# A change to a kernel

A Trainium2 kernel in Tile. Each change is traced through the code before it is run; then its result is given, and at the end why.

## The inputs

From the reference program:

~~~python
D_MODEL = 1024
BATCH = 1
SEQ = 1024
DEPTH = 1
GRID_W = 64
CTX_LEN = 256
N_FOURIER_GROUPS = 4
FOURIER_GROUP_W = 128
FOURIER_W = N_FOURIER_GROUPS * FOURIER_GROUP_W
N_HEADS = 8
QK_NOPE = 64
QK_ROPE = 32
HEAD_QK = QK_NOPE + QK_ROPE
V_DIM = 64
Q_LORA = 256
KV_LORA = 128
MLA_W = N_HEADS * V_DIM
N_BRANCH = 2
D_FF = 4 * D_MODEL
D_IN = FOURIER_W + Q_LORA + KV_LORA + QK_ROPE + N_BRANCH * D_MODEL
ROPE_THETA = 10000.0
Q_BLOCK = 128
EPS = 1e-6
DEPTH_2 = 2
N_MEM = 256
D_MAIN = D_MODEL
N_POOL_GROUPS = 4
POOL_WINDOWS = (2, 4, 8, 16)
POOL_GROUP = D_MAIN // N_POOL_GROUPS
FOX_HEADS = 16
FOX_HEAD_DIM = D_MAIN // FOX_HEADS
MEM_HEADS = 4
MEM_HEAD_DIM = 128
D_MEM = MEM_HEADS * MEM_HEAD_DIM
D_MIX = D_MAIN + D_MEM
D_IN_2 = 2 * D_MIX
N_A = DEPTH_2 // 2
N_B = DEPTH_2 - N_A
ALPHA = (2 * DEPTH_2) ** 0.25
BETA = (8 * DEPTH_2) ** -0.25
LN_EPS = 1e-5
_drawn_inputs = setup_inputs
def setup_inputs(seed=0):
    out = dict(first_inputs(seed))
    for name, value in second_inputs(seed + 1).items():
        if name != "x":
            out[name + "_2"] = value
    return out
def setup_inputs(seed=0):
    import zlib
    import numpy as np
    out = dict(_drawn_inputs(seed))
    spreads = {}
    factors = {'ctx': 8.0,
     'c_ctx': 6.529,
     'norm1_g': 7.826,
     'b_gate': 8.0,
     'q_norm_g': 8.0,
     'w_qb': 3.868,
     'kv_norm_g': 8.0,
     'q_gain': 8.0,
     'k_gain': 8.0,
     'mem_2': 3.037,
     'w_mem_kv_2': 2.868,
     'pool_scale_2': 3.3}
    for name, (base, spread) in spreads.items():
        noise = np.random.default_rng([zlib.crc32(name.encode()), seed]).standard_normal(out[name].shape)
        drawn = base * np.exp(spread * noise) if base else spread * noise
        out[name] = __import__('jax').numpy.asarray(drawn.astype(out[name].dtype))
    for name, factor in factors.items():
        out[name] = (out[name] * factor).astype(out[name].dtype)
    return out
~~~

## The kernel

This version passes the check below. Parts that the changes do not touch are left out, as marked.

~~~python
import math
from collections import deque
from contextlib import ExitStack
import numpy as np
import concourse.bass as bass
import concourse.tile as tile
from concourse import mybir
from concourse._compat import with_exitstack
F32 = mybir.dt.float32
F32R = mybir.dt.float32r
AF = mybir.ActivationFunctionType
ALU = mybir.AluOpType
AX = mybir.AxisListType
PSUM = bass.MemoryType.PSUM
DRAM = bass.MemoryType.DRAM
S = 1024
D = 1024
KD = 8
NCTX = 256
NMEM = 256
FW = 512
QL = 256
KVL = 128
RP = 32
HQ = 96
NH = 8
NK = S + NCTX
DFF = 4096
FH = 16
FD = 64
MH = 4
DMIX = 1536
KMIX = 12
WINDOWS = (2, 4, 8, 16)
ALPHA = 4.0 ** 0.25
EPS = 1e-6
LN_EPS = 1e-5
NEG = -(2.0 ** 100)
AHEAD = 2
C_RATE = 10.0
RAWB = 9
D_GATES = 2
MLA_RATE = 2.0
FOX_RATE = 3.5
PB = 5
LAST_RATE = 4.0
MEM_RATE = 12.0
QKB = 4
FOX_DELAY = 0.45
class Filler:
    def __init__(self):
        self.queue = deque()
        self.rate = 0.0
        self.owed = 0.0
    def add(self, *gens):
        self.queue.extend(gens)
    def deal(self, weight):
        self.owed += self.rate * weight
        while self.owed >= 1.0 and self.queue:
            self.owed -= 1.0
            self.one()
    def one(self):
        try:
            next(self.queue[0])
        except StopIteration:
            self.queue.popleft()
    def drain(self, until=lambda: False):
        while self.queue and not until():
            self.one()
        self.owed = 0.0
# ... lines 71 to 79 left out
):
# ... lines 81 to 85 left out
    def pool(name, bufs=1, space=None, side=None):
        kw = dict(name=name, bufs=bufs)
        if space is not None:
            kw["space"] = space
        if side is not None:
            kw["side"] = side
        if space is not DRAM:
            kw["reuse_waits"] = "tile"
        return tc.tile_pool(**kw)
    const = ctx.enter_context(pool("const"))
    wst = ctx.enter_context(ExitStack())
    wp = wst.enter_context(pool("wp"))
    ps = ctx.enter_context(pool("ps", space=PSUM))
    dr = ctx.enter_context(pool("dr", space=DRAM))
    W_RAW, W_SPL = 2, 3
    PS_S, PS_F = 3, 2
    def ps_s():
        return ps.tile([128, 512], F32, tag="s", name="ps_s", bufs=PS_S)
    def ps_f():
        return ps.tile([128, 512], F32, tag="f", name="ps_f", bufs=PS_F)
    def ps_t():
        return ps.tile([128, 512], F32, tag="t", name="ps_t", bufs=2)
    def ps_o():
        return ps.tile([128, 512], F32, tag="o", name="ps_o", bufs=1)
    def dram(name, shape, dt=F32):
        return dr.tile(list(shape), dt, name=name)
    def f(ap):
        return ap.bitcast(F32)
    def act_split(hi, lo, src):
        nc.scalar.copy(out=hi, in_=src)
        nc.vector.tensor_tensor(out=lo, in0=src, in1=f(hi), op=ALU.subtract)
    def dve_split(hi, lo, src):
        nc.vector.tensor_copy(out=hi, in_=src)
        nc.vector.tensor_tensor(out=lo, in0=src, in1=f(hi), op=ALU.subtract)
    def wload(ap, wp=wp, wide=1024, spl=None):
        p, a, b = ap.shape
        raw = wp.tile([128, wide], F32, tag="wraw", name="wraw", bufs=W_RAW)
        hi = wp.tile([128, wide], F32R, tag="whi", name="whi", bufs=spl or W_SPL)
        lo = wp.tile([128, wide], F32R, tag="wlo", name="wlo", bufs=spl or W_SPL)
        n = a * b
        nc.sync.dma_start(out=raw[:, :n].rearrange("p (a b) -> p a b", a=a), in_=ap)
        nc.scalar.copy(out=hi[:, :n], in_=raw[:, :n])
        nc.vector.tensor_tensor(out=lo[:, :n], in0=raw[:, :n], in1=f(hi[:, :n]), op=ALU.subtract)
        return (hi[:, :n].rearrange("p (a b) -> p a b", a=a), lo[:, :n].rearrange("p (a b) -> p a b", a=a))
    def wcols(w2d, c0, n, k0=0, k1=None, wp=wp):
        k1 = w2d.shape[0] // 128 if k1 is None else k1
        return wload(w2d[k0 * 128:k1 * 128, c0:c0 + n].rearrange("(k p) f -> p k f", p=128), wp)
    def mm3(o, lh, ll, rh, rl, first, last):
        nc.tensor.matmul(o, lhsT=lh, rhs=rh, start=first, stop=False)
        nc.tensor.matmul(o, lhsT=lh, rhs=rl, start=False, stop=False)
        nc.tensor.matmul(o, lhsT=ll, rhs=rh, start=False, stop=last)
    def half_of(x_, k, h, n=512):
        return x_[h][:, k, 0:n] if isinstance(x_, list) else x_[:, k, h * 512:h * 512 + n]
    def proj(w, xs, nk, n, halves=(0, 1), m0=0, m1=128, psf=ps_s):
        for h in halves:
            o = psf()
            for k in range(nk):
                mm3(o[:m1 - m0, :n], w[0][:, k, m0:m1], w[1][:, k, m0:m1],
                    half_of(xs[0], k, h, n), half_of(xs[1], k, h, n), k == 0, k == nk - 1)
            yield o
    def gproj(w, xs, nk, n, evict, halves=(0, 1)):
        for h in halves:
            o = ps_f()
            for k in range(nk):
                rh, rl = half_of(xs[0], k, h, n), half_of(xs[1], k, h, n)
                for i, (a, b) in enumerate(((w[0], rh), (w[0], rl), (w[1], rh))):
                    nc.tensor.matmul(o[:, :n], lhsT=a[:, k, :], rhs=b, start=(k == 0 and i == 0), stop=(k == nk - 1 and i == 2))
                    yield
            evict(h, o)
    def gblocks(items):
        w = items[0][0]()
        for i, (_, body) in enumerate(items):
            nxt = items[i + 1][0]() if i + 1 < len(items) else None
            yield from body(w)
            w = nxt
    filler = Filler()
    ident = const.tile([128, 128], F32, name="ident")
    nc.sync.dma_start(out=ident, in_=t_ident)
    def after(inst, other):
        tc.add_manual_dep(inst.ins, other.ins.name, mybir.DependencyInfo(mybir.DependencyClass.NoSync, mybir.DependencyReason.DATA),
                          reason="order")
    def transpose(o, i):
        return nc.tensor.transpose(o, i, ident[:i.shape[0], :i.shape[0]])
    identr = const.tile([128, 128], F32R, name="identr")
    nc.scalar.copy(out=identr, in_=ident)
    ones2 = const.tile([128, 2], F32, name="ones2")
    nc.vector.memset(ones2, 1.0)
    mhalf = const.tile([128, 16], F32, name="mhalf")
    nc.vector.memset(mhalf, -0.5)
    maskr = const.tile([128, 128], F32R, name="maskr")
    cnt = const.tile([128, 4, 16], F32, name="cnt")
    def pow_mhalf(o, i, n):
        nc.gpsimd.tensor_tensor(out=o, in0=i, in1=mhalf[:, :n], op=ALU.pow)
    cols = const.tile([128, 96], F32, name="cols")
    cols2 = const.tile([128, 43], F32, name="cols2")
    C_C, C_CC, C_N1, C_N2, C_BG, C_AB = 0, 8, 16, 24, 32, 48
    C_QN, C_KN, C_LG, C_LB, C_PS = 0, 2, 3, 19, 35
    qgb = const.tile([128, HQ], F32, name="qgb")
    kgb = const.tile([128, HQ], F32, name="kgb")
    sc2 = const.tile([128, KD, 2], F32, name="sc2")
    modc = const.tile([128, 48], F32, name="modc")
    modx = const.tile([128, 32], F32, name="modx")
    a1x = const.tile([128, KD], F32, name="a1x")
    a1c = const.tile([128, KD], F32, name="a1c")
    a2x = const.tile([128, KD], F32, name="a2x")
    xtst = ExitStack()
    xp = xtst.enter_context(pool("xt"))
    rows = xp.tile([96, 128], F32, name="rows")
    rows2 = xp.tile([43, 128], F32, name="rows2")
# ... lines 195 to 197 left out
    sg = xp.tile([128, 16], F32, name="sgc")
# ... lines 199 to 221 left out
    psch = const.tile([128, KD], F32, name="psch")
# ... lines 223 to 236 left out
    def rms_cols(pool_, src, width, eps):
        junk = pool_.tile([128, D], F32, tag="junk", name="junk", bufs=1)
        ss = pool_.tile([128, 1], F32, tag="ss", name="ss", bufs=4)
        nc.scalar.activation(out=junk[:, :width], in_=src, func=AF.Square, accum_out=ss)
        r = pool_.tile([128, 1], F32, tag="rr", name="rr", bufs=4)
        nc.vector.tensor_scalar(out=r, in0=ss, scalar1=1.0 / width, scalar2=eps, op0=ALU.mult, op1=ALU.add)
        pow_mhalf(r, r, 1)
        return r
    hst = ctx.enter_context(ExitStack())
    hp = hst.enter_context(pool("hp", side="right"))
    hx = [hp.tile([128, KD, S], F32R, name=f"hx{i}") for i in range(2)]
    cst = ExitStack()
    hcp = cst.enter_context(pool("hcp", side="right"))
    hc = [hcp.tile([128, KD, NCTX], F32R, name=f"hc{i}") for i in range(2)]
# ... lines 251 to 253 left out
    def ada_block(jb, fast):
        acc = ps_s()
        da = None
        if fast:
            da = xp.tile([128, 512], F32, tag="da", name="da", bufs=2)
        for kk in range(2):
            aw = xp.tile([128, 4, 512], F32, tag="aw", name="aw", bufs=3)
# ... lines 261 to 269 left out
        ab = cols[:, C_AB + 4 * jb:C_AB + 4 * jb + 4]
        def fin(tt, src):
            nc.vector.tensor_tensor(out=mv[:, tt, c4], in0=src, in1=ab, op=ALU.add)
            if jb >= 2:
                j0 = 4 * (jb - 2)
                nc.vector.scalar_tensor_tensor(out=a1[tt][:, j0:j0 + 4], in0=mv[:, tt, c4], scalar=1.0,
                                               in1=cols[:, C_N1 + j0:C_N1 + j0 + 4], op0=ALU.add, op1=ALU.mult)
        def rest():
            mr = xp.tile([2, 512], F32, tag="mr", name="mr", bufs=2)
            nc.vector.tensor_copy(out=mr, in_=acc[:2, :])
            t = ps_t()
            for m in range(4):
                transpose(t[:, 2 * m:2 * m + 2], mr[:, m * 128:(m + 1) * 128])
            for tt in range(1 if fast else 0, 2):
                fin(tt, t[:, 0:8].rearrange("p (m t) -> p t m", t=2)[:, tt, :])
# ... lines 285 to 291 left out
    def load_x(src, t, key):
        xt = xp.tile([128, D], F32, tag="xt", name="xt", bufs=8)
        nc.sync.dma_start(out=xt, in_=src[t * 128:(t + 1) * 128, :])
        r = rms_cols(xp, xt, D, EPS)
        nc.vector.tensor_scalar(out=xt, in0=xt, scalar1=r, scalar2=None, op0=ALU.mult)
        xts[key, t] = xt
    def modulated(key, t0, nt, dst, k, tt):
        p = ps_t()
        for t in range(nt):
            transpose(p[:, t * 128:(t + 1) * 128], xts[key, t0 + t][:, k * 128:(k + 1) * 128])
        n = nt * 128
        hf = xp.tile([128, 512], F32, tag="hf", name="hf", bufs=2)
        nc.scalar.activation(out=hf[:, :n], in_=p[:, :n], func=AF.Identity,
                             scale=a1[tt][:, k:k + 1], bias=sh1[tt][:, k:k + 1])
        (act_split if k % 2 else dve_split)(dst[0][:, k, t0 * 128:t0 * 128 + n], dst[1][:, k, t0 * 128:t0 * 128 + n], hf[:, :n])
# ... lines 307 to 329 left out
    qlt = [qt_p.tile([128, 2, S], F32R, name=f"qlt{i}") for i in range(2)]
    kvt = [qt_p.tile([128, NK], F32R, name=f"kvt{i}") for i in range(2)]
    krt = qt_p.tile([128, 10, RP], F32, name="krt")
    with pool("low") as lp:
        wl = [lp.tile([128, KD, 416], F32R, name=f"wl{i}") for i in range(2)]
        for kk in range(4):
            raw = wp.tile([128, 1024], F32, tag="wraw", name="wlr", bufs=W_RAW)[:, :832].rearrange("p (a b) -> p a b", a=2)
            nc.sync.dma_start(out=raw, in_=w_in0[kk * 256:(kk + 1) * 256, FW:FW + 416].rearrange("(k p) f -> p k f", p=128))
            act_split(wl[0][:, 2 * kk:2 * kk + 2, :], wl[1][:, 2 * kk:2 * kk + 2, :], raw)
        def low(src, nt, t0, has_q):
            c0 = 0 if has_q else QL
            n = 416 - c0
            for g in range(0, nt, 4):
                m = min(4, nt - g)
                lts = []
                for t in range(g, g + m):
# ... lines 346 to 349 left out
                    lt = lp.tile([128, 384], F32, tag="lt", name="lt", bufs=6)
# ... lines 351 to 358 left out
                for j in ((0, 1, 2) if has_q else (2,)):
# ... lines 360 to 362 left out
                    hf = lp.tile([128, 512], F32, tag="hf2", name="hf2", bufs=2)
# ... lines 364 to 375 left out
    hb = const.tile([128, 16], F32, name="hb")
    nc.vector.tensor_scalar(out=hb, in0=cols[:, C_BG:C_BG + 16], scalar1=0.5, scalar2=None, op0=ALU.mult)
    def gate_item(m):
        def evict(h, o):
            sg = gst.tile([128, 512], F32, tag="sg", name="sg", bufs=2)
            nc.scalar.activation(out=sg, in_=o, func=AF.Tanh, scale=0.5, bias=hb[:, m:m + 1])
            nc.sync.dma_start(out=d_sg[m, :, h * 512:(h + 1) * 512], in_=sg)
        return (lambda: wcols(w_in0, 928 + m * 128, 128)), (lambda w: gproj(w, hx, KD, 512, evict))
    def gates(n):
        m0 = gate_next[0]
        gate_next[0] += n
        return gblocks([gate_item(m) for m in range(m0, m0 + n)])
    with pool("qk") as qp:
        rope = qp.tile([128, 8, 2, RP], F32, name="rope")
        nc.sync.dma_start(out=rope, in_=t_rope)
        tabs = []
        for nm, gb in (("q", qgb), ("k", kgb)):
            gt = qp.tile([128, 9, HQ], F32, name=f"gt{nm}")
            st = qp.tile([128, 8, RP], F32, name=f"st{nm}")
            nc.vector.tensor_copy(out=gt, in_=gb.rearrange("p (o e) -> p o e", o=1).to_broadcast([128, 9, HQ]))
            nc.vector.tensor_tensor(out=gt[:, 0:8, 64:96], in0=gt[:, 0:8, 64:96], in1=rope[:, :, 0, :], op=ALU.mult)
            gsw = qp.tile([128, RP], F32, name=f"gsw{nm}")
# ... lines 398 to 405 left out
        krg = qp.tile([128, 10, RP], F32, name="krg")
        krt2 = qp.tile([128, 8, RP], F32, tag="rtmp", name="krt2", bufs=2)
# ... lines 408 to 416 left out
        def bch(r, n):
            return r.rearrange("p (h o) -> p h o", o=1).to_broadcast([128, NH, n])
        def normed_q(raw, r, t, mine):
# ... lines 420 to 422 left out
            tmp = qp.tile([128, NH, RP], F32, tag="rtmp", name="rtmp", bufs=2)
# ... lines 424 to 434 left out
        def behind(inst, mine):
            if newest[0] is not mine:
                after(inst, newest[0])
        def head_rstd(sq, extra):
            ss = qp.tile([128, NH], F32, tag="hss", name="hss", bufs=4)
            newest[0] = nc.vector.tensor_reduce(out=ss, in_=sq, axis=AX.X, op=ALU.add)
            if extra is not None:
                nc.vector.tensor_scalar(out=ss, in0=ss, scalar1=extra, scalar2=None, op0=ALU.add)
            nc.vector.tensor_scalar(out=ss, in0=ss, scalar1=1.0 / HQ, scalar2=EPS, op0=ALU.mult, op1=ALU.add)
            pow_mhalf(ss, ss, NH)
            return ss
        def fourier_item(m):
            def evict(h, o):
                sg = gst.tile([128, 512], F32, tag="sg", name="fts", bufs=2)
                nc.scalar.copy(out=sg, in_=o)
                nc.sync.dma_start(out=d_ft[m, :, h * 512:(h + 1) * 512], in_=sg)
            return (lambda: wcols(w_in0, m * 128, 128)), (lambda w: gproj(w, hx, KD, 512, evict))
        def emit_t(raws, dst, t0, h):
            n = len(raws) * 128
            p = ps_t()
            for i, r in enumerate(raws):
                transpose(p[:HQ, i * 128:(i + 1) * 128], r[:, h, :])
            hi = qp.tile([HQ, 512], F32R, tag="thi", name="thi", bufs=2)
            lo = qp.tile([HQ, 512], F32R, tag="tlo", name="tlo", bufs=2)
            act_split(hi[:, :n], lo[:, :n], p[:HQ, :n])
            nc.sync.dma_start(out=dst[0][h, :, t0:t0 + n], in_=f(hi[:, :n]))
            nc.sync.dma_start(out=dst[1][h, :, t0:t0 + n], in_=f(lo[:, :n]))
        wk = wload(w_kvb[0].rearrange("p (a f) -> p a f", a=1), spl=W_SPL)
        krs = qp.tile([128, 10], F32, name="krs")
        for t in range(10):
            kj = qp.tile([128, RP], F32, tag="kj", name="kj", bufs=2)
            nc.scalar.activation(out=kj, in_=krt[:, t, :], func=AF.Square, accum_out=krs[:, t:t + 1])
        def key_tile(t):
            raw = qp.tile([128, NH, HQ], F32, tag="raw", name="raw", bufs=RAWB)
            sq = qp.tile([128, NH, HQ], F32, tag="sq", name="sq", bufs=2)
            vt = qp.tile([128, NH, 128], F32R, tag="vt", name="vt", bufs=2)
# ... lines 471 to 489 left out
        def query_weights():
            for i in range(2):
                wr = wp.tile([128, 1024], F32, tag="wraw", name="wqr", bufs=W_RAW)[:, :768].rearrange("p (a b) -> p a b", a=2)
                nc.sync.dma_start(out=wr, in_=w_qb[0, :, i * 384:(i + 1) * 384].rearrange("(k p) f -> p k f", p=128))
                wq.append([qp.tile([128, 2, 384], F32R, name=f"wq{i}{j}") for j in range(2)])
                act_split(wq[i][0], wq[i][1], wr)
        def query_tile(t):
            raw = qp.tile([128, NH, HQ], F32, tag="raw", name="raw", bufs=RAWB)
            sq = qp.tile([128, NH, HQ], F32, tag="sq", name="sq", bufs=2)
# ... lines 499 to 517 left out
        tiles = [(make(t0 + i), gi) for gi, (make, _, t0, n) in enumerate(groups) for i in range(n)]
# ... lines 519 to 539 left out
    def load_head(h, qh, kh, vt):
        for i in range(2):
            nc.sync.dma_start(out=f(qh[i]), in_=d_q[i][h])
            nc.sync.dma_start(out=f(kh[i]), in_=d_k[i][h])
        nc.sync.dma_start(out=f(vt), in_=d_v[:, :, h, :])
    def head_tiles(p, b):
        return ([p.tile([HQ, S], F32R, name=f"q{b}{i}") for i in range(2)],
                [p.tile([HQ, NK], F32R, name=f"k{b}{i}") for i in range(2)],
                p.tile([128, 10, 128], F32R, name=f"v{b}"))
# ... lines 549 to 552 left out
    with pool("fou") as fp:
        cs = [fp.tile([128, 256], F32R, name=f"cs{i}") for i in range(2)]
        csr = wp.tile([128, 1024], F32, tag="wraw", name="csr", bufs=W_RAW)[:, :256]
        nc.sync.dma_start(out=csr, in_=t_cs)
        act_split(cs[0], cs[1], csr)
        tb = [fp.tile([128, 4, 1024], F32R, name=f"tb{i}") for i in range(2)]
        for j in range(4):
            tr = wp.tile([128, 1024], F32, tag="wraw", name="tr", bufs=W_RAW)
# ... lines 561 to 564 left out
        for g in range(4):
            ft = fp.tile([128, S], F32, tag="ft", name="ft", bufs=1)
            nc.sync.dma_start(out=ft, in_=d_ft[g])
            sd = fp.tile([128, 512], F32, tag="sd", name="sd", bufs=1)
            vh = fp.tile([128, 1024], F32R, tag="vh", name="vh", bufs=1)
            vl = fp.tile([128, 1024], F32R, tag="vl", name="vl", bufs=1)
            v = fp.tile([128, 1024], F32, tag="v", name="v", bufs=1)
# ... lines 572 to 577 left out
            for m in range(2):
# ... lines 579 to 583 left out
                uh = fp.tile([128, 4, 256], F32R, tag="uh", name="uh", bufs=2)
                ul = fp.tile([128, 4, 256], F32R, tag="ul", name="ul", bufs=2)
                ut = fp.tile([128, 4, 256], F32, tag="v", name="ut", bufs=1)
                d13 = fp.tile([128, 256], F32, tag="d13", name="d13", bufs=1)
# ... lines 588 to 595 left out
            fm = [fp.tile([128, S], F32R, tag=f"fm{i}", name=f"fms{i}", bufs=1) for i in range(2)]
# ... lines 597 to 607 left out
    def mem_kv(mp):
        memt = [mp.tile([128, KD, NMEM], F32R, name=f"memt{i}") for i in range(2)]
        mraw = []
        for t in range(2):
            r = wp.tile([128, D], F32, tag="wraw", name="mraw", bufs=W_RAW)
# ... lines 613 to 622 left out
        def key_item(l, h):
            def evict(_, o):
                mk = [mp.tile([128, NMEM], F32R, tag=f"mk{i}", name=f"mk{i}", bufs=2) for i in range(2)]
                act_split(mk[0], mk[1], o[:, :NMEM])
                for i in range(2):
                    nc.sync.dma_start(out=d_mk[l][i][:, h, :], in_=f(mk[i]))
            return (lambda: wcols(w_mem_kv_2[l], h * 128, 128)), (lambda w: gproj(w, memt, KD, NMEM, evict, (0,)))
        def value_items(l):
            o2 = []
            def body(kk, w):
# ... lines 633 to 641 left out
                if kk == 3:
                    for t in range(2):
                        mvt = [mp.tile([128, 512], F32R, tag=f"mv{i}", name=f"mv{i}", bufs=1) for i in range(2)]
# ... lines 645 to 653 left out
    def attention(ap_, half, passes, nkeys, scale, diag, vblk, vparts, dh, finish, pbufs=3):
# ... lines 655 to 658 left out
        def scores():
            den.append(ap_.tile([128, 4, 4], F32, tag="den", name="den", bufs=3))
            for qi in range(4):
# ... lines 662 to 665 left out
                mx = ap_.tile([128, 4], F32, tag="mx", name="mx", bufs=4)
# ... lines 667 to 679 left out
                nm = ap_.tile([128, 1], F32, tag="nm", name="nm", bufs=4)
# ... lines 681 to 688 left out
                for ci, (a, b) in enumerate(chunks):
                    if diag:
                        p = ap_.tile([128, b - a], F32, tag=f"p{i}{ci}", name="p", bufs=1)
                    else:
                        p = ap_.tile([128, b - a], F32, tag=f"p{ci}", name="p", bufs=PB + ci)
# ... lines 694 to 698 left out
        def weights_t(j):
            q0 = max(0, j - 4 * half) if diag else 0
            t = ps_t()
            for qi in range(q0, 4):
                transpose(t[:, qi * 128:(qi + 1) * 128], pts[qi][j // 4][:, j % 4 * 128:j % 4 * 128 + 128])
            hi = ap_.tile([128, 512], F32R, tag="phi", name="phi", bufs=pbufs)
            lo = ap_.tile([128, 512], F32R, tag="plo", name="plo", bufs=pbufs)
            sl = slice(q0 * 128, 512)
            act_split(hi[:, sl], lo[:, sl], t[:, sl])
            return hi, lo, sl
        def reciprocals():
            rc = ap_.tile([128, 4], F32, tag="rc", name="rc", bufs=2)
# ... lines 711 to 715 left out
            rbs = ap_.tile([128, 4, 128], F32, tag="rb", name="rb", bufs=1)
# ... lines 717 to 720 left out
            rb = ap_.tile([128, 512], F32, tag="rbt", name="rbt", bufs=2)
# ... lines 722 to 760 left out
    def fold_out(ap_, o, rb, dst_dram):
        lo = ap_.tile([64, 512], F32, tag="olo", name="olo", bufs=1)
        nc.scalar.copy(out=lo, in_=o[64:128, :])
        nc.vector.tensor_tensor(out=lo, in0=o[0:64, :], in1=lo, op=ALU.add)
        nc.vector.tensor_tensor(out=lo, in0=lo, in1=rb[0:64, :], op=ALU.mult)
        nc.sync.dma_start(out=dst_dram, in_=lo)
    with pool("mla") as ap_:
        mla_t.append(head_tiles(ap_, 1))
        def ada_cols(g):
            acc = ap_.tile([128, 512], F32, tag="acc", name="acc", bufs=1)
            for k in range(KD):
                aw = ap_.tile([128, 512], F32, tag="aw", name="aw2", bufs=2)
# ... lines 773 to 786 left out
        def both(a, b):
            for _ in a:
                next(b, None)
                yield
            for _ in b:
                pass
        def late_part():
            m0 = gate_next[0]
            def ada_all():
                for g in range(8):
                    yield from ada_cols(g)
            yield from gblocks([gate_item(m) for m in range(m0, m0 + 2)])
            yield from both(gblocks([gate_item(m) for m in range(m0 + 2, 16)]), ada_all())
            hst.close()
            with pool("memp", side="right") as mp:
                yield from mem_kv(mp)
        filler.rate = MLA_RATE
        filler.add(late_part())
        def mla_units():
            for h in range(NH):
                qh, kh, vt = mla_t[h % 2]
                def fin(half, o, rb, h=h):
                    fold_out(ap_, o, rb, d_at[h // 2, (h % 2) * 64:(h % 2) * 64 + 64, half * 512:(half + 1) * 512])
                for half in range(2):
                    if half and h + 1 < NH:
                        load_head(h + 1, *mla_t[(h + 1) % 2])
                    yield 0.0, attention(ap_, half, ((qh[0], kh[0]), (qh[0], kh[1]), (qh[1], kh[0])), NK, HQ ** -0.5, False,
                                         lambda j, vt=vt: (vt[:, j, :],), 1, 64, fin)
# ... lines 815 to 822 left out
    def tok_bcast(np_, cols4):
        rb = np_.tile([128, 4, 128], F32, tag="rb4", name="rb4", bufs=1)
        nc.vector.tensor_copy(out=rb, in_=cols4.rearrange("p (t o) -> p t o", o=1).to_broadcast([128, 4, 128]))
        t = ps_t()
        for i in range(4):
            transpose(t[:, i * 128:(i + 1) * 128], rb[:, i, :])
        o = np_.tile([128, 512], F32, tag="bc", name="bc", bufs=2)
        nc.scalar.copy(out=o, in_=t)
        return o
    def tok_sum(s_):
        t = ps_t()
        for i in range(4):
            nc.tensor.matmul(t[:, 2 * i:2 * i + 2], lhsT=s_[:, i * 128:(i + 1) * 128], rhs=ones2, start=True, stop=True)
        return t[:, 0:8].rearrange("p (t o) -> p t o", o=2)[:, :, 0]
    def rstd_half(np_, src, h, eps):
        acc = np_.tile([128, 512], F32, tag="sqa", name="sqa", bufs=1)
        for k in range(KD):
            sl = src[:, k, h * 512:(h + 1) * 512]
            if k == 0:
                nc.scalar.activation(out=acc, in_=sl, func=AF.Square)
                continue
            sq = np_.tile([128, 512], F32, tag="sq", name="sq2", bufs=2)
            nc.scalar.activation(out=sq, in_=sl, func=AF.Square)
            nc.vector.tensor_tensor(out=acc, in0=acc, in1=sq, op=ALU.add)
        s_ = tok_sum(acc)
        r = np_.tile([128, 4], F32, tag="r4", name="r4", bufs=4)
        nc.vector.tensor_scalar(out=r, in0=s_, scalar1=1.0 / D, scalar2=eps, op0=ALU.mult, op1=ALU.add)
        pow_mhalf(r, r, 4)
        return tok_bcast(np_, r)
    m0st.close()
    gst_.close()
    xst = ctx.enter_context(ExitStack())
    xrp = xst.enter_context(pool("xr", side="right"))
    xr = xrp.tile([128, KD, S], F32, name="xr")
    def load_sg(tp, m):
        sg = tp.tile([128, S], F32, tag="sga", name="sga", bufs=2)
        nc.sync.dma_start(out=sg, in_=d_sg[m])
        return sg
    with pool("fmp", side="right") as tp:
        fm = [tp.tile([128, 4, S], F32R, name=f"fm{i}") for i in range(2)]
# ... lines 863 to 865 left out
        for m2 in range(4):
            w = wcols(w_fourier[0], m2 * 256, 256)
            for mm in range(2):
                m = 2 * m2 + mm
# ... lines 870 to 876 left out
    for h in range(2):
        for i in range(2):
            y[i].append(yp.tile([128, KD, 512], F32R, tag=f"y{i}{h}", name=f"y{i}{h}"))
    w2st = ExitStack()
    w2p = w2st.enter_context(pool("w2p"))
    with pool("atp") as tp:
        at = [tp.tile([128, 4, S], F32R, name=f"at{i}") for i in range(2)]
        for j in range(4):
            for h in range(2):
                sl = slice(h * 512, (h + 1) * 512)
                a = tp.tile([128, 512], F32, tag="ar", name="ar", bufs=2)
                nc.sync.dma_start(out=a, in_=d_at[j][:, sl])
                act_split(at[0][:, j, sl], at[1][:, j, sl], a)
        for m2 in range(4):
            w = wcols(w_mla_o[0], m2 * 256, 256)
            for mm in range(2):
                m = 2 * m2 + mm
                sg = load_sg(tp, 8 + m)
                for h, o in enumerate(proj(w, at, 4, 512, m0=mm * 128, m1=mm * 128 + 128)):
                    sl = slice(h * 512, (h + 1) * 512)
                    nc.vector.scalar_tensor_tensor(out=sg[:, sl], in0=sg[:, sl], scalar=1.0, in1=o, op0=ALU.add, op1=ALU.mult)
                    nc.vector.tensor_tensor(out=sg[:, sl], in0=xr[:, m, sl], in1=sg[:, sl], op=ALU.add)
                    act_split(y[0][h][:, m, :], y[1][h][:, m, :], sg[:, sl])
    hid_p = [w2st.enter_context(pool("hid0"))]
    with pool("xt2") as xp:
        def w_out_block(ws, h, ms, onto=True):
            for m in ms:
                (o,) = proj(ws[m % 4], y, KD, 512, halves=(h,))
                sl = xr[:, m, h * 512:(h + 1) * 512]
                if onto:
                    nc.vector.scalar_tensor_tensor(out=sl, in0=o, scalar=g1[:, m:m + 1], in1=sl, op0=ALU.mult, op1=ALU.add)
                else:
                    nc.scalar.activation(out=sl, in_=o, func=AF.Copy, scale=g1[:, m:m + 1])
        ws = [wcols(w_out[0], m * 128, 128, wp=(w2p if m % 2 else wp)) for m in range(4)]
        w_out_block(ws, 0, range(4), False)
        for g in range(2):
            xts = []
            for t in range(4):
                xt = xp.tile([128, D], F32, tag="xt", name="xt2", bufs=4)
                nc.sync.dma_start(out=xt, in_=x2d[(4 * g + t) * 128:(4 * g + t + 1) * 128, :])
                xts.append(xt)
            for k in range(KD):
                p = ps_t()
                for t in range(4):
                    transpose(p[:, t * 128:(t + 1) * 128], xts[t][:, k * 128:(k + 1) * 128])
                sl = xr[:, k, g * 512:(g + 1) * 512]
                if g == 0 and k < 4:
                    nc.vector.tensor_tensor(out=sl, in0=sl, in1=p, op=ALU.add)
                else:
                    nc.scalar.copy(out=sl, in_=p)
        w_out_block(ws, 1, range(4))
        ws = [wcols(w_out[0], m * 128, 128, wp=(w2p if m % 2 else wp)) for m in range(4, 8)]
    n2st = ExitStack()
    np_ = n2st.enter_context(pool("n2p"))
    rbs2 = []
    for h in range(2):
        w_out_block(ws, h, range(4, 8))
        rbs2.append(rstd_half(np_, xr, h, EPS))
    with yst:
        h2 = [[], []]
        for h in range(2):
            for i in range(2):
                h2[i].append(yp.tile([128, KD, 512], F32R, tag=f"y{i}{h}", name=f"h2{i}{h}"))
        def modulate2(h):
            for k in range(KD):
                tmp = np_.tile([128, 512], F32, tag="tmp", name="tmp", bufs=3)
                nc.vector.scalar_tensor_tensor(out=tmp, in0=xr[:, k, h * 512:(h + 1) * 512], scalar=a2x[:, k:k + 1], in1=rbs2[h],
                                               op0=ALU.mult, op1=ALU.mult)
                nc.scalar.activation(out=h2[0][h][:, k, :], in_=tmp, func=AF.Identity, bias=sh2[:, k:k + 1])
                nc.vector.scalar_tensor_tensor(out=h2[1][h][:, k, :], in0=tmp, scalar=sh2[:, k:k + 1], in1=f(h2[0][h][:, k, :]),
                                               op0=ALU.add, op1=ALU.subtract)
        def mlp_chunk(cch, dp):
            hid = [dp.tile([128, 2, S], F32R, tag=f"hid{i}", name=f"hid{i}", bufs=1) for i in range(2)]
            wu = [wcols(w_up[0], cch * 256 + j * 128, 128) for j in range(2)]
            def up(j, h):
                (o,) = proj(wu[j], h2, KD, 512, halves=(h,))
                r = dp.tile([128, 512], F32, tag="rl", name="rl", bufs=2)
                nc.scalar.activation(out=r, in_=o, func=AF.Relu)
                nc.vector.tensor_tensor(out=r, in0=o, in1=r, op=ALU.mult)
                act_split(hid[0][:, j, h * 512:(h + 1) * 512], hid[1][:, j, h * 512:(h + 1) * 512], r)
            def down(h):
                for m in range(KD):
                    o = ps_s()
                    for j in range(2):
                        mm3(o, wd[j][0][:, 0, m * 128:(m + 1) * 128], wd[j][1][:, 0, m * 128:(m + 1) * 128],
                            hid[0][:, j, h * 512:(h + 1) * 512], hid[1][:, j, h * 512:(h + 1) * 512], j == 0, j == 1)
                    sl = xr[:, m, h * 512:(h + 1) * 512]
                    nc.vector.scalar_tensor_tensor(out=sl, in0=o, scalar=g2[:, m:m + 1], in1=sl, op0=ALU.mult, op1=ALU.add)
            if cch == 0:
                up(0, 0)
                up(1, 0)
# ... lines 968 to 973 left out
            for j in range(2):
                r0 = cch * 256 + j * 128
                wd.append(wload(w_down[0, r0:r0 + 128, :].rearrange("p (a f) -> p a f", a=1), w2p))
            down(0)
            if cch == 0:
# ... lines 979 to 981 left out
        modulate2(0)
        mlp_chunk(0, hid_p[0])
        n2st.close()
        with pool("hid1") as dp:
            hid_p.append(dp)
            for cch in range(1, DFF // 256):
                mlp_chunk(cch, hid_p[cch % 2])
    w2st.close()
    nc.sync.dma_start(out=cnt, in_=t_cnt)
    with pool("mk") as kp:
        mraw = kp.tile([128, 128], F32, name="mskraw")
        nc.sync.dma_start(out=mraw, in_=t_mask)
        nc.scalar.copy(out=maskr, in_=mraw)
    def silu_gate(gp, o, dst):
        th = gp.tile([128, 512], F32, tag="th", name="th", bufs=1)
        nc.scalar.activation(out=th, in_=o, func=AF.Tanh, scale=0.5)
        nc.vector.scalar_tensor_tensor(out=dst, in0=th, scalar=1.0, in1=o, op0=ALU.add, op1=ALU.mult)
    def mem_units(l, h, q, mp, fin):
        mk = [mp.tile([128, NMEM], F32R, tag=f"mk{i}", name=f"mk{i}", bufs=2) for i in range(2)]
        mvv = [mp.tile([128, 2, 128], F32R, tag=f"mv{i}", name=f"mv{i}", bufs=2) for i in range(2)]
        for i in range(2):
            nc.sync.dma_start(out=f(mk[i]), in_=d_mk[l][i][:, h, :])
            nc.sync.dma_start(out=f(mvv[i]), in_=d_mv[l][i][:, :, h * 128:(h + 1) * 128])
        return [(0.0, attention(mp, half, ((q[0], mk[0]), (q[0], mk[1]), (q[1], mk[0])), NMEM, 128 ** -0.5, False,
                                lambda j: (mvv[0][:, j, :], mvv[1][:, j, :]), 2, 128, fin, 2)) for half in range(2)]
    def mem_head(l, h, xs, mp, fin, psf):
        w = wcols(w_in_2[l], 1024 + h * 128, 128)
        q = [mp.tile([128, S], F32R, tag=f"mq{i}", name=f"mq{i}", bufs=1) for i in range(2)]
        for hf, o in enumerate(proj(w, xs, KD, 512, psf=psf)):
            act_split(q[0][:, hf * 512:(hf + 1) * 512], q[1][:, hf * 512:(hf + 1) * 512], o)
        stream(mem_units(l, h, q, mp, fin))
    x2st = ctx.enter_context(ExitStack())
    xsp = x2st.enter_context(pool("xs"))
    xs = [xsp.tile([128, KD, S], F32R, name=f"xs{i}") for i in range(2)]
# ... lines 1016 to 1020 left out
    def out_acc(ytiles, row0, first, after=None):
# ... lines 1022 to 1036 left out
    np_ = lnst.enter_context(pool("ln"))
    def layer_norm0(h):
        for t in range(4 * h, 4 * h + 4):
            n_ = np_.tile([128, D], F32, tag="n", name="n_", bufs=2)
            st = np_.tile([128, 2, 6], F32, tag="st", name="st0", bufs=2)
# ... lines 1042 to 1048 left out
            ag = np_.tile([128, 2], F32, tag="ag", name="ag0", bufs=2)
            nc.vector.bn_aggr(out=ag, in_=st.rearrange("p a b -> p (a b)"))
            r = np_.tile([128, 1], F32, tag="r", name="r0", bufs=2)
# ... lines 1052 to 1057 left out
            for k2 in range(2):
                p = ps_t()
                hf = np_.tile([128, 4, 128], F32, tag="hf", name="hf0", bufs=2)
# ... lines 1061 to 1066 left out
    with pool("l0m") as lp:
        for h2_ in range(2):
            ym = [lp.tile([128, 2, S], F32R, tag=f"yt{i}", name=f"ym{i}", bufs=1) for i in range(2)]
            for h in range(2 * h2_, 2 * h2_ + 2):
                sg = lp.tile([128, S], F32, tag="sg", name="sgm", bufs=1)
                def fin(half, o, rb, h=h, sg=sg, ym=ym):
                    sl = slice(half * 512, (half + 1) * 512)
                    nc.vector.scalar_tensor_tensor(out=sg[:, sl], in0=sg[:, sl], scalar=0.5, in1=rb, op0=ALU.mult, op1=ALU.mult)
                    nc.vector.tensor_tensor(out=sg[:, sl], in0=o, in1=sg[:, sl], op=ALU.mult)
                    act_split(ym[0][:, h % 2, sl], ym[1][:, h % 2, sl], sg[:, sl])
# ... lines 1077 to 1081 left out
    with pool("l0") as lp:
        for g in range(4):
            wlen = WINDOWS[g]
            pm = [lp.tile([128, 2, S], F32R, tag=f"pm{i}", name=f"pm{i}", bufs=1) for i in range(2)]
            for j in range(2):
                w = wcols(wi, g * 256 + j * 128, 128)
                ub = lp.tile([128, 16 + S], F32, tag="ub", name="ub", bufs=2)
# ... lines 1089 to 1093 left out
                while step < wlen:
                    nxt = lp.tile([128, 16 + S], F32, tag="sb", name="sb", bufs=2)
# ... lines 1096 to 1104 left out
            yt = [lp.tile([128, 2, S], F32R, tag=f"yt{i}", name=f"yt{i}", bufs=1) for i in range(2)]
            sgs = []
            for j in range(2):
                w = wcols(wi, 1536 + g * 256 + j * 128, 128)
                sg = lp.tile([128, S], F32, tag="sg", name="sg2", bufs=2)
# ... lines 1110 to 1125 left out
    def store_v(v2, t, o):
        vt = vsp.tile([128, 8, 128], F32R, tag="vt", name="vt1", bufs=1)
        act_split(vt[:, :, 0:64], vt[:, :, 64:128], o.rearrange("p (h e) -> p h e", h=8))
        nc.sync.dma_start(out=d_fv[:, t, v2 * 8:(v2 + 1) * 8, :], in_=f(vt))
    def fox_v(v2, tg):
        os_ = [ps_s(), ps_s(), ps_f(), ps_f()]
        for kk in range(4):
            w = wcols(w_kv_shared, D + v2 * 512, 512, 2 * kk, 2 * kk + 2)
            for ti in range(4):
                t = 4 * tg + ti
                for k in range(2):
                    kg = 2 * kk + k
                    mm3(os_[ti], xs[0][:, kg, t * 128:(t + 1) * 128], xs[1][:, kg, t * 128:(t + 1) * 128],
                        w[0][:, k, :], w[1][:, k, :], kg == 0, kg == KD - 1)
        for ti in range(4):
            store_v(v2, 4 * tg + ti, os_[ti])
    def fox_gate():
        with pool("fg") as gp:
            wf = gp.tile([128, KD, 16], F32, name="wf")
            wfr = gp.tile([128, KD, 48], F32R, name="wfr")
# ... lines 1146 to 1148 left out
            bf = gp.tile([16, 1], F32, name="bf")
            nc.sync.dma_start(out=bf, in_=b_forget.rearrange("(p o) -> p o", o=1))
            z = gp.tile([16, S], F32, name="z")
            for h in range(2):
# ... lines 1153 to 1157 left out
                zl = gp.tile([16, 512], F32, tag="zl", name="zl", bufs=1)
# ... lines 1159 to 1161 left out
            e = gp.tile([16, S], F32, name="e")
# ... lines 1163 to 1167 left out
            cum = gp.tile([16, S], F32, name="cum")
            nc.vector.tensor_tensor_scan(out=cum, data0=e, data1=z, initial=0.0, op0=ALU.mult, op1=ALU.add)
            nc.vector.tensor_scalar(out=cum, in0=cum, scalar1=-8.0, scalar2=None, op0=ALU.mult)
            ch = [gp.tile([16, S], F32R, name=f"ch{i}") for i in range(2)]
# ... lines 1172 to 1198 left out
    def silu_item(m, gp, sg):
        def evict(h, o):
            silu_gate(gp, o, sg[h])
        return (lambda: wcols(wi, 1536 + m * 128, 128)), (lambda w: gproj(w, xs, KD, 512, evict))
    xfill = Filler()
    with pool("l1m", side="right") as lp:
        def mem_q_item(h, q):
            def evict(hf, o):
                sl = slice(hf * 512, (hf + 1) * 512)
                act_split(q[0][:, sl], q[1][:, sl], o)
            return (lambda: wcols(wi, 1024 + h * 128, 128)), (lambda w: gproj(w, xs, KD, 512, evict))
        def mem_operands(h):
            q = [lp.tile([128, S], F32R, tag=f"mq{i}", name=f"mq{i}", bufs=2) for i in range(2)]
            sg = [lp.tile([128, 512], F32, tag=f"msg{i}", name=f"msg{i}", bufs=2) for i in range(2)]
            return q, sg, [mem_q_item(h, q), silu_item(8 + h, lp, sg)]
        def mem_stream():
# ... lines 1215 to 1218 left out
            for h in range(MH):
                def fin1(half, o, rb, h=h, sg=sg):
                    ot = lp.tile([128, 512], F32, tag="ot", name="ot", bufs=2)
                    nc.vector.scalar_tensor_tensor(out=ot, in0=sg[half], scalar=0.5, in1=rb, op0=ALU.mult, op1=ALU.mult)
                    nc.vector.tensor_tensor(out=ot, in0=o, in1=ot, op=ALU.mult)
                    nc.sync.dma_start(out=d_y[8 + h, :, half * 512:(half + 1) * 512], in_=ot)
# ... lines 1225 to 1238 left out
    def new_heads():
        return [fx.tile([128, S], F32R, name=f"{n}{b}") for n in ("qa", "qb", "ka", "kb") for b in range(2)]
# ... lines 1241 to 1246 left out
    def qk_items(m):
        def evict(is_q, h, o):
            hi = fx.tile([128, 512], F32R, tag="qkh", name="qkh", bufs=QKB)
            lo = fx.tile([128, 512], F32R, tag="qkl", name="qkl", bufs=QKB)
            act_split(hi, lo, o)
            staged.append((is_q, h, hi, lo))
        def item(w2, is_q):
            return (lambda: wcols(w2, m * 128, 128)), (lambda w: gproj(w, xs, KD, 512, lambda h, o: evict(is_q, h, o)))
        return [item(w_kv_shared, False), item(wi, True)]
    def fox_stack(m, b):
        r = slice(b * 64, b * 64 + 64)
        for is_q, h, hi, lo in staged:
            cl = slice(h * 512, (h + 1) * 512)
            if is_q:
                dests = ((qa[b][0:64, cl], hi), (qa[b][64:128, cl], lo), (qb2[b][0:64, cl], hi))
            else:
                dests = ((ka[b][0:64, cl], hi), (ka[b][64:128, cl], hi), (kb2[b][0:64, cl], lo))
            for d_, s_ in dests:
                nc.sync.dma_start(out=f(d_), in_=f(s_[r, :]))
        for i in range(2):
            nc.sync.dma_start(out=f(kb2[b][64 + i:65 + i, :]), in_=d_cum[i][2 * m + b:2 * m + b + 1, :])
    def fox_operands(m):
        sg = [fx.tile([128, 512], F32, tag=f"sg{i}", name=f"sg3{i}", bufs=2) for i in range(2)]
        return sg, qk_items(m) + [silu_item(m, fx, sg)]
    def fox_head(h, sg):
        b = h % 2
        vt = fx.tile([128, 8, 128], F32R, tag="vh", name="vhf", bufs=2)
        nc.sync.dma_start(out=f(vt), in_=d_fv[:, :, h, :])
        r, r2 = slice(b * 64, b * 64 + 64), slice(64 - b * 64, 128 - b * 64)
        def fin(half, o, rb):
            lo = fx.tile([128, 512], F32, tag="olo", name="olo", bufs=1)
            nc.vector.scalar_tensor_tensor(out=sg[half][r, :], in0=sg[half][r, :], scalar=0.5, in1=rb[r, :], op0=ALU.mult, op1=ALU.mult)
            nc.scalar.copy(out=lo[r, :], in_=o[r2, :])
            nc.vector.tensor_tensor(out=lo[r, :], in0=o[r, :], in1=lo[r, :], op=ALU.add)
            nc.vector.tensor_tensor(out=lo[r, :], in0=lo[r, :], in1=sg[half][r, :], op=ALU.mult)
            nc.sync.dma_start(out=d_y[h // 2, r, half * 512:(half + 1) * 512], in_=lo[r, :])
# ... lines 1283 to 1289 left out
    def w_out_mm(o, y, k, cc, start, stop):
        mm3(o, y[0], y[1], wo[k][0][:, cc * 512:(cc + 1) * 512], wo[k][1][:, cc * 512:(cc + 1) * 512], start, stop)
    def load_split(raw, hi, lo, src):
        nc.sync.dma_start(out=raw, in_=src)
        act_split(hi, lo, raw)
    def y_rows(k, n, t):
        return d_y[k:k + n, :, t * 128:(t + 1) * 128].rearrange("k p t -> p k t")
    def last_part():
# ... lines 1298 to 1300 left out
        for k in range(KMIX):
            wo[k] = [wop.tile([128, D], F32R, name=f"wo{k}{i}") for i in range(2)]
        n_raw = [0]
        def raw_tile():
            n_raw[0] += 1
            i = n_raw[0] % 3
            if i == 2:
                return wop.tile([128, 512], F32, tag="raw", name="wraw", bufs=1)
            return fx.tile([128, 512], F32, tag=f"sg{i}", name="wraws", bufs=2)
        for k0 in (8, 0, 4):
            yh = fx.tile([128, 512], F32R, tag="qkh", name="yh0", bufs=QKB)
            yl = fx.tile([128, 512], F32R, tag="qkl", name="yl0", bufs=QKB)
# ... lines 1313 to 1353 left out
    with pool("fin", side="right") as fp:
        def load_y(t):
            yh = fp.tile([128, KMIX, 128], F32R, tag="yh", name="yh", bufs=3)
            yl = fp.tile([128, KMIX, 128], F32R, tag="yl", name="yl", bufs=3)
            for k0 in (8, 0, 4):
                raw = fp.tile([128, 4, 128], F32, tag="yraw", name="yraw", bufs=3)
                load_split(raw, yh[:, k0:k0 + 4, :], yl[:, k0:k0 + 4, :], y_rows(k0, 4, t))
            return [(yh[:, k, :], yl[:, k, :]) for k in range(KMIX)]
        y7 = [fp.tile([128, 1, 128], F32R, name=f"y7{i}") for i in range(2)]
        load_split(fp.tile([128, 1, 128], F32, name="y7raw"), y7[0], y7[1], y_rows(7, 1, 0))
# ... lines 1364 to 1366 left out
        for a in (ln_g_2[0:1, :], ln_b_2[0:1, :], ln_g_2[1:2, :], ln_b_2[1:2, :]):
            v_ = fp.tile([128, D], F32, name=f"vec{len(vecs)}")
# ... lines 1369 to 1373 left out
        for t in range(8):
# ... lines 1375 to 1377 left out
            zt = fp.tile([128, D], F32, tag="zt", name="zt", bufs=3)
# ... lines 1379 to 1381 left out
            st = fp.tile([128, 2, 6], F32, tag="st", name="st", bufs=2)
# ... lines 1383 to 1390 left out
            ag = fp.tile([128, 2], F32, tag="ag", name="ag", bufs=2)
            nc.vector.bn_aggr(out=ag, in_=st.rearrange("p a b -> p (a b)"))
            r = fp.tile([128, 1], F32, tag="rf", name="rf", bufs=2)
# ... lines 1394 to 1399 left out
def _tables():
# ... lines 1401 to 1404 left out
    col = np.tile(np.arange(64, dtype=f32), S // 64)
# ... lines 1406 to 1408 left out
    sign = np.tile(np.repeat([-1.0, 1.0], 8), 2)
# ... lines 1410 to 1416 left out
    k1 = np.arange(4)
# ... lines 1418 to 1427 left out
_INS = [
# ... lines 1429 to 1432 left out
_OUTS = [((1, 1024, 1024), "float32")]
def kernel(**inputs):
# ... lines 1435 to 1439 left out
    for name in _INS:
        a = np.ascontiguousarray(inputs[name])
        arrays[f"in_{name}_dram"] = a
        args.append(nc.dram_tensor(f"in_{name}_dram", a.shape, mybir.dt.from_np(a.dtype), kind="ExternalInput").ap())
    for i, a in enumerate(_tables()):
        arrays[f"table_{i}_dram"] = a
        args.append(nc.dram_tensor(f"table_{i}_dram", a.shape, mybir.dt.from_np(a.dtype), kind="ExternalInput").ap())
    for i, (shape, dtype) in enumerate(_OUTS):
        dt = mybir.dt.from_np(np.dtype(dtype))
        args.append(nc.dram_tensor(f"out_{i}_dram", shape, dt, kind="ExternalOutput").ap())
# ... lines 1450 to 1455 left out
~~~

## The check

Each version is built for the chip and then run in the instruction-level simulator with its race detector on. The run must end, and the outputs must be finite and agree with the reference within bounds. A version can fail by a data race, a semaphore race, a deadlock, NaN or inf, wrong values, a read of memory that it has not written, or a refusal by the build. The simulator fills memory that was never written with NaN and refuses most reads of bytes that still belong to an earlier tile. Tile gives a tile its slot at its first write; tiles of one tag take their slots in the order in which the code first writes them, while other ready work may be reordered; a deadlock over slots is found when the kernel is built. The race detector takes semaphore waits and drains, with what follows from them, as order. Queue order serves between TensorE's matmuls and transposes, except in the row-tile case below; on another engine it does not order a compute instruction's write after an earlier compute instruction's read, whatever the distance. It also counts as data races, when nothing orders them, two engines on one PSUM bank and 32-partition quadrant, reads included; two matmuls from different row tiles of one tiling mode into one bank and quadrant; and two Pool instructions in which different Q7 cores both read or both write the same 16 partitions, the cores being counted from each operand's start partition. A wait on an engine's compute instruction covers its earlier compute instructions. Most reads of SBUF or PSUM bytes last written under another tensor's name are refused, padding included.

## Change 1, to the kernel above

~~~diff
--- before.py
+++ after.py
@@ -117,19 +117,20 @@
     def dve_split(hi, lo, src):
         nc.vector.tensor_copy(out=hi, in_=src)
         nc.vector.tensor_tensor(out=lo, in0=src, in1=f(hi), op=ALU.subtract)
-    def wload(ap, wp=wp, wide=1024, spl=None):
+    def wload(ap, wp=wp, wide=1024, spl=None, pair=None):
         p, a, b = ap.shape
         raw = wp.tile([128, wide], F32, tag="wraw", name="wraw", bufs=W_RAW)
-        hi = wp.tile([128, wide], F32R, tag="whi", name="whi", bufs=spl or W_SPL)
-        lo = wp.tile([128, wide], F32R, tag="wlo", name="wlo", bufs=spl or W_SPL)
+        if pair is None:
+            pair = [wp.tile([128, wide], F32R, tag=f"w{n}", name=f"w{n}", bufs=spl or W_SPL) for n in ("hi", "lo")]
+        hi, lo = pair
         n = a * b
         nc.sync.dma_start(out=raw[:, :n].rearrange("p (a b) -> p a b", a=a), in_=ap)
         nc.scalar.copy(out=hi[:, :n], in_=raw[:, :n])
         nc.vector.tensor_tensor(out=lo[:, :n], in0=raw[:, :n], in1=f(hi[:, :n]), op=ALU.subtract)
         return (hi[:, :n].rearrange("p (a b) -> p a b", a=a), lo[:, :n].rearrange("p (a b) -> p a b", a=a))
-    def wcols(w2d, c0, n, k0=0, k1=None, wp=wp):
+    def wcols(w2d, c0, n, k0=0, k1=None, wp=wp, pair=None):
         k1 = w2d.shape[0] // 128 if k1 is None else k1
-        return wload(w2d[k0 * 128:k1 * 128, c0:c0 + n].rearrange("(k p) f -> p k f", p=128), wp)
+        return wload(w2d[k0 * 128:k1 * 128, c0:c0 + n].rearrange("(k p) f -> p k f", p=128), wp, pair=pair)
     def mm3(o, lh, ll, rh, rl, first, last):
         nc.tensor.matmul(o, lhsT=lh, rhs=rh, start=first, stop=False)
         nc.tensor.matmul(o, lhsT=lh, rhs=rl, start=False, stop=False)
@@ -834,8 +835,8 @@
         for i in range(4):
             nc.tensor.matmul(t[:, 2 * i:2 * i + 2], lhsT=s_[:, i * 128:(i + 1) * 128], rhs=ones2, start=True, stop=True)
         return t[:, 0:8].rearrange("p (t o) -> p t o", o=2)[:, :, 0]
-    def rstd_half(np_, src, h, eps):
-        acc = np_.tile([128, 512], F32, tag="sqa", name="sqa", bufs=1)
+    def sum_squares(np_, src, h):
+        acc = np_.tile([128, 512], F32, tag="sqa", name="sqa", bufs=2)
         for k in range(KD):
             sl = src[:, k, h * 512:(h + 1) * 512]
             if k == 0:
@@ -844,11 +845,13 @@
             sq = np_.tile([128, 512], F32, tag="sq", name="sq2", bufs=2)
             nc.scalar.activation(out=sq, in_=sl, func=AF.Square)
             nc.vector.tensor_tensor(out=acc, in0=acc, in1=sq, op=ALU.add)
+        return acc
+    def rstd_tok(np_, acc, eps):
         s_ = tok_sum(acc)
         r = np_.tile([128, 4], F32, tag="r4", name="r4", bufs=4)
         nc.vector.tensor_scalar(out=r, in0=s_, scalar1=1.0 / D, scalar2=eps, op0=ALU.mult, op1=ALU.add)
         pow_mhalf(r, r, 4)
-        return tok_bcast(np_, r)
+        return r
     m0st.close()
     gst_.close()
     xst = ctx.enter_context(ExitStack())
@@ -901,15 +904,13 @@
     with pool("xt2") as xp:
         def w_out_block(ws, h, ms, onto=True):
             for m in ms:
-                (o,) = proj(ws[m % 4], y, KD, 512, halves=(h,))
+                (o,) = proj(ws[m], y, KD, 512, halves=(h,))
                 sl = xr[:, m, h * 512:(h + 1) * 512]
                 if onto:
                     nc.vector.scalar_tensor_tensor(out=sl, in0=o, scalar=g1[:, m:m + 1], in1=sl, op0=ALU.mult, op1=ALU.add)
                 else:
                     nc.scalar.activation(out=sl, in_=o, func=AF.Copy, scale=g1[:, m:m + 1])
-        ws = [wcols(w_out[0], m * 128, 128, wp=(w2p if m % 2 else wp)) for m in range(4)]
-        w_out_block(ws, 0, range(4), False)
-        for g in range(2):
+        def transposed_x(g):
             xts = []
             for t in range(4):
                 xt = xp.tile([128, D], F32, tag="xt", name="xt2", bufs=4)
@@ -924,14 +925,25 @@
                     nc.vector.tensor_tensor(out=sl, in0=sl, in1=p, op=ALU.add)
                 else:
                     nc.scalar.copy(out=sl, in_=p)
-        w_out_block(ws, 1, range(4))
-        ws = [wcols(w_out[0], m * 128, 128, wp=(w2p if m % 2 else wp)) for m in range(4, 8)]
+        ws = []
+        for m in range(8):
+            pair = None
+            if m in (3, 7):
+                pair = hid_p[0].tile([128, 2, S], F32R, tag=f"hid{m // 4}", name="ws", bufs=1)
+                pair = [pair[:, i, :] for i in range(2)]
+            ws.append(wcols(w_out[0], m * 128, 128, wp=(w2p if m % 2 else wp), pair=pair))
+        w_out_block(ws, 0, range(4), False)
+        transposed_x(0)
+        w_out_block(ws, 0, range(4, 8))
+        transposed_x(1)
     n2st = ExitStack()
     np_ = n2st.enter_context(pool("n2p"))
-    rbs2 = []
-    for h in range(2):
-        w_out_block(ws, h, range(4, 8))
-        rbs2.append(rstd_half(np_, xr, h, EPS))
+    acc = sum_squares(np_, xr, 0)
+    w_out_block(ws, 1, range(2))
+    r = rstd_tok(np_, acc, EPS)
+    w_out_block(ws, 1, range(2, 4))
+    rbs2 = [tok_bcast(np_, r)]
+    w_out_block(ws, 1, range(4, 8))
     with yst:
         h2 = [[], []]
         for h in range(2):
@@ -963,7 +975,9 @@
                     sl = xr[:, m, h * 512:(h + 1) * 512]
                     nc.vector.scalar_tensor_tensor(out=sl, in0=o, scalar=g2[:, m:m + 1], in1=sl, op0=ALU.mult, op1=ALU.add)
             if cch == 0:
+                acc = sum_squares(np_, xr, 1)
                 up(0, 0)
+                rbs2.append(tok_bcast(np_, rstd_tok(np_, acc, EPS)))
                 up(1, 0)
                 modulate2(1)
             else:
~~~

### Trace

1. The hunks, in order.
   - `wload`: takes `pair`. Without it, it draws hi and lo from tags `whi` and `wlo` with `spl or W_SPL` bufs. The `wraw` tile is unchanged.
   - `wcols`: passes `pair` on.
   - `rstd_half` is split into `sum_squares` (tag `sqa`, bufs 1 to 2) and `rstd_tok` (tag `r4`). `tok_bcast` is now called by the users.
   - `w_out_block`: `ws[m % 4]` becomes `ws[m]`.
   - The x load becomes `transposed_x(g)`. All eight `ws` are made first, and m = 3 and 7 use tiles of `hid_p[0]`, tags `hid0` and `hid1`. The order becomes block(0, 0..3), x(0), block(0, 4..7), x(1).
   - The half 1 blocks now all stand in the `n2p` section, around `sum_squares`, `rstd_tok` and `tok_bcast` of half 0.
   - `mlp_chunk(0)`: half 1 statistics go around `up(0, 0)`, before `modulate2(1)`.

2. Tags and shapes in `wload`. The comprehension's `n` runs over "hi" and "lo", giving tags `whi` and `wlo` as before; it has its own scope, and `n = a * b` follows. `w_out[0]` has 1024 rows, so `wcols` gives a = 8, b = 128, n = 1024. Each `pair[:, i, :]` is [128, 1024] F32R out of [128, 2, 1024], so `hi[:, :n]` covers it exactly. ScalarE writes hi and VectorE writes lo, both in SBUF, and mm3 reads those F32R bytes. These operands are legal, and written under the name `ws` before they are read.

3. Does the hid tile clash with the MLP's own `hid0` and `hid1`? `mlp_chunk(0, hid_p[0])` takes tiles of shape [128, 2, S] with bufs=1 from the same tags. Their first writes wait for the release of the `ws` tiles for m = 3 and m = 7. Those are last read in block(1, 2..3) and block(1, 4..7), both ahead of `mlp_chunk` in the code and with no need of its results. Closed by that order.

4. Arithmetic on `xr`. For half 0, m = 0..3: the first block uses `AF.Copy` with scale g1, then x(0) adds the transpose for k < 4. For k = 4..7 x(0) copies, then block(0, 4..7) accumulates. For half 1, x(1) copies all eight k, then the three blocks range(2), range(2, 4), range(4, 8) accumulate each m once. Every (m, h) gets x plus g1 times the product once. `ws[m]` now has eight entries, so the index matches. Values are right if the run gets that far.

5. Statistics. `sum_squares(np_, xr, 0)` comes after half 0 is complete, because block(0, 4..7) precedes it. `rbs2[0]` exists before `modulate2(0)`. In chunk 0, `sum_squares(np_, xr, 1)` follows block(1, 4..7), and `rbs2.append` stands before `modulate2(1)`. `n2st.close()` comes after `mlp_chunk(0, ...)`, so `np_` is still open. `down(0)`, which changes `xr` half 0, comes later and touches the other half. The `sqa` growth is 512 × 4 = 2 KiB per partition; other growth in `n2p` is none. The values `r` and `acc` are plain rebinds, and the `acc` in `mlp_chunk` is local.

6. Slots for the eight weight pairs, all made before the first block. The code says `wp=(w2p if m % 2 else wp)` and `if m in (3, 7)`.
   - m = 0: `wp` whi/wlo, first tile.
   - m = 1: `w2p`, first tile.
   - m = 2: `wp`, second.
   - m = 3: `hid0`.
   - m = 4: `wp`, third.
   - m = 5: `w2p`, second.
   - m = 6: `wp`, fourth.
   - m = 7: `hid1`.

   `W_RAW, W_SPL = 2, 3` and no `spl` is passed, so `wp` has three slots for each of whi and wlo. `w2p` uses two of its three. The raw tiles are two per pool and free as soon as a split has read them, so they do not block.

7. Can the fourth `wp` tile find a slot? Its first write is `nc.scalar.copy(out=hi[:, :n], ...)` for m = 6. Slots are held by m = 0, 2 and 4. A slot is freed only after all its tile's accessors. Last readers:
   - `ws[0]`: `w_out_block(ws, 1, range(2))`.
   - `ws[2]`: `w_out_block(ws, 1, range(2, 4))`.
   - `ws[4]`: `w_out_block(ws, 1, range(4, 8))`.

   The old code used `ws[0]` for both halves before making the second four, so its m = 6 tile had a predecessor that could retire. Here each holder stays live until half 1.

8. Can half 1 matmuls run ahead of the stuck m = 6 tile, since ready work may be reordered? Each `proj` call takes `o = psf()`, i.e. `ps_s`, tag `s`, three banks. Tiles of that tag are first written in code order: (h0, m0..3), (h0, m4), (h0, m5), (h0, m6), (h0, m7), then (h1, m0). The tile for (h0, m6) is first written by `mm3(..., w[0][:, k, ...])` with `ws[6]`. So (h1, m0) cannot start writing its bank before the (h0, m6) matmul has.

9. The chain, link by link. The split of `ws[6]` waits for a `wp` whi slot. The earliest release is `ws[0]`, after the (h1, m0) matmuls. Those wait for the tag `s` order behind the (h0, m6) matmul. That matmul reads `ws[6]`, which is not written. The loop closes. Taking `ws[2]` or `ws[4]` instead only moves the release later. Could a hidden line raise `W_SPL`? The only printed assignment is 3, and at 4 the two pools would hold all eight without the `hid` pairs. The pool total of 3 + 3 + 2 equals eight, but the parity split asks `wp` for four and leaves one of `w2p` idle.

10. Remaining places, briefly. `tok_sum` and `tok_bcast` share tag `t` with two bufs. For half 0 `tok_sum` is followed by block(1, 2..3) on tag `s`, and its `t` tile is freed by the `tensor_scalar` that makes `r`. `r4` has four bufs for two tiles, `bc` two for two. None adds a cycle. The out-of-view part of `mlp_chunk` lies after this section and does not decide it.

11. Weighing. The arithmetic, the borrowed `hid` tiles and the moved statistics close. The fourth `wp` weight pair does not: with three slots and holders last read in half 1, the cycle of step 9 exists on every schedule that keeps the tag order. It should be found as a slot deadlock when the kernel is built, before any value is computed.

Verdict before the run: it deadlocks (chance of passing: 4 in 100).

### Result

The version deadlocked.

~~~text
DeadlockException: Deadlock detected!
Tile whi_9035 (needed by I-9038, InstTensorCopy from kernel.py::128) is waiting for a slot of tag 'whi' (without tag= or offset=, a tile's tag is its name) of pool 'wp' (bufs=3); all of that tag's slots are held by whi_9000, whi_9012, whi_9023.
Tile wraw_9661 (needed by I-9664, InstDMACopy from kernel.py::127) is waiting for a slot of tag 'wraw' (without tag= or offset=, a tile's tag is its name) of pool 'wp' (bufs=2); all of that tag's slots are held by wraw_9034, wraw_9655.
Tile whi_9806 (needed by I-9809, InstTensorCopy from kernel.py::128) is waiting for a slot of tag 'whi' (without tag= or offset=, a tile's tag is its name) of pool 'w2p' (bufs=3); all of that tag's slots are held by whi_9006, whi_9029, whi_9800.
Tile wraw_10143 (needed by I-10146, InstDMACopy from kernel.py::127) is waiting for a slot of tag 'wraw' (without tag= or offset=, a tile's tag is its name) of pool 'w2p' (bufs=2); all of that tag's slots are held by wraw_10137, wraw_9805.
If the tiles on a line above must be live at the same time, raise bufs= for their tag or give some of them another tag.
  line 1464, in kernel: with _tile.TileContext(nc) as tc:
~~~

## Trying a fix

Step 9 found this cycle: `whi_9035` is the m = 6 tile, and `whi_9000`, `whi_9012` and `whi_9023` are m = 0, 2 and 4 in `wp` (bufs=3). Before chunk 0's weights, `w2p` holds only `whi_9006` and `whi_9029`, so m = 6 can take its idle third pair.

~~~diff
--- before.py
+++ after.py
@@ -932,5 +932,5 @@
                 pair = hid_p[0].tile([128, 2, S], F32R, tag=f"hid{m // 4}", name="ws", bufs=1)
                 pair = [pair[:, i, :] for i in range(2)]
-            ws.append(wcols(w_out[0], m * 128, 128, wp=(w2p if m % 2 else wp), pair=pair))
+            ws.append(wcols(w_out[0], m * 128, 128, wp=(w2p if m % 2 or m == 6 else wp), pair=pair))
         w_out_block(ws, 0, range(4), False)
         transposed_x(0)
~~~

The eight pairs then split 3 in `wp` (0, 2, 4), 3 in `w2p` (1, 5, 6) and 2 in `hid0` and `hid1` (3, 7), so every split can run before half 0. Chunk 0's down weights must now wait for `ws[1]`, whose readers precede them and need nothing from them. No space is added by the patch. The second `sqa` slot of the change adds 2 KiB to `n2p`, and the full SBUF total rests partly on left-out lines, a small risk. Chance of passing: 88 in 100.

The patched version passed the check.

The run confirms that moving m = 6 to `w2p` clears the cycle and that the rest of the change passes the check; the patched version was not run on a chip. The patch cures the fault for the check and keeps the whole change. It gives up the idle third `w2p` pair: chunk 0's first down weights can be split only after one of `ws[1]`, `ws[5]` and `ws[6]` is released. The SBUF total, left open in the forecast, raised no refusal.

## Why change 1 failed

The rule is Tile's slot order together with the code's counts: when all slots of a tag are held, a new tile's first write waits until one of the holders is released, and tiles of one tag are first written in code order. The message confirms the slots. Before change 1 the second four weight pairs were made in the code only after both halves had used the first four, so the last readers of the m = 0 and m = 2 pairs came ahead of every use of the m = 6 tile, and their slots could be freed for it.

On a chip. The build stops while the instructions are being ordered, so no program exists and nothing reaches a chip.

The trace in hindsight. The forecast was right. Step 6 decided it by dealing the eight pairs to their pools; step 7 named the last readers, and steps 8 and 9 closed the loop through tag `s`. The result settles step 9's doubt about a raised `W_SPL`: the message prints `bufs=3`. The patched version settles that the borrowed `hid0` and `hid1` tiles, the moved statistics and the `xr` order of steps 3 to 5 hold in the check, since it keeps all of them. The trace named no second fault, and none showed once the first was gone. The left-out part of `mlp_chunk` carried none of the argument.

To carry over. When a change makes all weight tiles before the first use and splits them over pools by index, deal each index to its pool and tag and compare each count with `bufs`, since a matching grand total hides one overfull pool. Then find whether the earliest release sits behind a use of the waiting tile, PSUM tag order included.
